# A change to a kernel

A Trainium2 kernel in raw Bass. Each change is traced through the code before it is run; then its result is given, and at the end why.

## The inputs

From the reference program:

~~~python
D_MODEL = 1024
BATCH = 1
SEQ = 512
DEPTH = 2
CTX_LEN = 256
GRID_W = 64
HEAD_DIM = 64
N_MIXERS = 4
GROUP_WIDTH = D_MODEL // N_MIXERS
GROUP_HEADS = GROUP_WIDTH // HEAD_DIM
Q_BLOCK = 128
MLA_NOPE = HEAD_DIM
MLA_ROPE = HEAD_DIM // 2
MLA_V = HEAD_DIM
MLA_KV_RANK = D_MODEL // 8
SWA_KV_HEADS = GROUP_HEADS // 2
SWA_WINDOW = 128
SWA_BLOCK = 128
NA_KH = 8
NA_KW = 16
NA_QB_W = 16
NA_KB_W = NA_QB_W + NA_KW
RET_CHUNK = 128
PEER_HEADS = 8
PEER_NKEYS = 128
PEER_EXPERTS = PEER_NKEYS * PEER_NKEYS
PEER_TOPK = 16
PEER_DKEY = 256
PEER_TOKEN_BLOCK = 128
ADA_CHUNKS = 6
ROPE_BASE = 10000.0
EPS = 1e-6
NEG_INF = -1e30
IN_SPLITS = (
    GROUP_HEADS * (MLA_NOPE + MLA_ROPE),
    MLA_KV_RANK,
    MLA_ROPE,
    GROUP_HEADS * HEAD_DIM,
    SWA_KV_HEADS * HEAD_DIM,
    SWA_KV_HEADS * HEAD_DIM,
    GROUP_WIDTH,
    GROUP_WIDTH,
    GROUP_WIDTH,
    GROUP_WIDTH,
    GROUP_WIDTH,
    GROUP_WIDTH,
    GROUP_WIDTH,
    GROUP_WIDTH,
)
def setup_inputs(seed: int = 0) -> dict:
    key = jax.random.key(seed)
    ks = jax.random.split(key, 26)
    f32 = jnp.float32
    L, D, H = DEPTH, D_MODEL, GROUP_HEADS
    nrm = lambda k, shape, s: jax.random.normal(k, shape, f32) * s
    gain = lambda k, shape: 1.0 + 0.02 * jax.random.normal(k, shape, f32)
    decay0 = jnp.asarray(np.log(2.0 ** (5 + np.arange(H)) - 1.0), f32)
    return {
        "x": nrm(ks[0], (BATCH, SEQ, D), 1.0),
        "c": nrm(ks[1], (BATCH, D), 1.0),
        "ctx": nrm(ks[2], (BATCH, CTX_LEN, D), 1.0),
        "c_ctx": nrm(ks[3], (D,), 1.0),
        "ada_w": nrm(ks[4], (L, D, ADA_CHUNKS * D), 0.5 * D ** -0.5),
        "ada_b": nrm(ks[5], (L, ADA_CHUNKS * D), 0.01),
        "norm_mix_g": gain(ks[6], (L, D)),
        "w_in": nrm(ks[7], (L, D, IN_WIDTH), D ** -0.5),
        "mla_kv_norm_g": gain(ks[8], (L, MLA_KV_RANK)),
        "mla_w_ukv": nrm(ks[9], (L, MLA_KV_RANK, H * (MLA_NOPE + MLA_V)), MLA_KV_RANK ** -0.5),
        "swa_sink": nrm(ks[10], (L, H), 0.5),
        "na_rpb": nrm(ks[11], (L, H, 2 * NA_KH - 1, 2 * NA_KW - 1), 0.1),
        "ret_decay_f": decay0 + nrm(ks[12], (L, H), 0.1),
        "ret_decay_b": decay0 + nrm(ks[13], (L, H), 0.1),
        "ret_gn_f": gain(ks[14], (L, GROUP_WIDTH)),
        "ret_gn_b": gain(ks[15], (L, GROUP_WIDTH)),
        "mix_beta": gain(ks[16], (L, D)),
        "w_out": nrm(ks[17], (L, D, D), D ** -0.5),
        "norm_ffn_g": gain(ks[18], (L, D)),
        "peer_wq": nrm(ks[19], (L, D, PEER_HEADS * PEER_DKEY), D ** -0.5),
        "peer_k1": nrm(ks[20], (L, PEER_NKEYS, PEER_DKEY // 2), (PEER_DKEY // 2) ** -0.5),
        "peer_k2": nrm(ks[21], (L, PEER_NKEYS, PEER_DKEY // 2), (PEER_DKEY // 2) ** -0.5),
        "peer_u": nrm(ks[22], (L, PEER_EXPERTS, D), D ** -0.5),
        "peer_v": nrm(ks[23], (L, PEER_EXPERTS, D), 0.5),
        "final_norm_g": gain(ks[24], (D,)),
    }
def setup_inputs(seed=0):
    import zlib
    import numpy as np
    out = dict(_drawn_inputs(seed))
    spreads = {}
    factors = {'ada_b': 2.798,
     'norm_mix_g': 4.054,
     'mla_kv_norm_g': 8.0,
     'swa_sink': 8.0,
     'na_rpb': 8.0,
     'ret_gn_f': 7.492,
     'ret_gn_b': 7.307,
     'mix_beta': 5.813,
     'norm_ffn_g': 24.704,
     'final_norm_g': 8.216}
    for name, (base, spread) in spreads.items():
        noise = np.random.default_rng([zlib.crc32(name.encode()), seed]).standard_normal(out[name].shape)
        drawn = base * np.exp(spread * noise) if base else spread * noise
        out[name] = jnp.asarray(drawn.astype(out[name].dtype))
    for name, factor in factors.items():
        out[name] = (out[name] * factor).astype(out[name].dtype)
    return out
~~~

## The kernel

This version passes the check below. Parts that the changes do not touch are left out, as marked.

~~~python
from contextlib import ExitStack
import numpy as np
import concourse.bass as bass
from concourse import mybir
F32 = mybir.dt.float32
U32 = mybir.dt.uint32
ALU = mybir.AluOpType
ACT = mybir.ActivationFunctionType
AX = mybir.AxisListType.X
P = 128
D = 1024
KD = D // P
LAYERS = 2
NCTX, NLAT = 256, 512
TILES = (NCTX + NLAT) // P
CT = NCTX // P
TOK = NCTX + NLAT
HEADS, HD = 4, 64
GW = HEADS * HD
MLA_QK = 96
GRID = 64
ROWS = NLAT // GRID
NA_PITCH = 48
IN_WIDTH = 3104
C_QCKV, C_KR, C_SWA, C_NAQK, C_NAV_RQ, C_RKV, C_GATE = 0, 512, 544, 1056, 1568, 2080, 2592
IN_CHUNKS = (C_QCKV, C_SWA, C_NAQK, C_NAV_RQ, C_RKV, C_GATE)
CH = 512
GROUP_K = 4
WRING = 3
ADA_CHUNKS = 6 * D // CH
PH, NKEYS, TOPK = 8, 128, 16
SLOTS = PH * TOPK
EXPERTS = NKEYS * NKEYS
EPS = 1e-6
NEG = -1e30
MLA_SCALE = float(MLA_QK) ** -0.5
UVRING = 11
BATCH = 4
def col_starts():
    first = np.clip(np.arange(4) * 16 - 8, 0, GRID - 16)
    return [int(v) for v in np.minimum(first, GRID - 32)]
def na_mask():
    out = np.zeros((4, P, ROWS, 32), np.float32)
    p = np.arange(P)
    for j, cb in enumerate(col_starts()):
        q = 16 * j + 8 * (p // HD) + p % 8
        cs = np.clip(q - 8, 0, GRID - 16)[:, None]
        k = cb + np.arange(32)[None, :]
        ok = (k >= cs) & (k < cs + 16)
        out[j] = np.where(ok, 0.0, NEG)[:, None, :]
    return out.reshape(4, P, ROWS, 4, 8).transpose(0, 1, 3, 2, 4).reshape(4, P, 256)
def constants():
# ... lines 53 to 55 left out
    pos = np.zeros((P, 2, P), np.float32)
# ... lines 57 to 63 left out
    def rope(dim):
        quarter = dim // 4
        inv = np.float32(10000.0) ** (-np.arange(quarter, dtype=np.float32) / np.float32(quarter))
        ang = (grid[:, :, None] * inv.astype(np.float32)).astype(np.float32)
        both = np.stack([np.cos(ang), np.sin(ang)], 1).astype(np.float32)
        return both.reshape(NLAT // P, P, 4 * quarter).transpose(1, 0, 2)
    return {
# ... lines 71 to 77 left out
        "c_iota": np.tile(np.arange(TOPK, dtype=np.float32), (P, 1)),
    }
class Chain:
    def __init__(self, eng, sem):
        self.eng, self.sem, self.n = eng, sem, 0
    def __call__(self, ins):
        self.n += 1
        ins.then_inc(self.sem, 1)
        self.eng.wait_ge(self.sem, self.n)
def attention_items(kind, layer):
    items = []
    for t in range(CT if layer == LAYERS - 1 else 0, TILES):
        for h in range(HEADS):
            if t < CT:
                spans = [(0, NCTX)]
            elif kind == "mla":
                spans = [(0, TOK)]
            elif kind == "swa":
                lo, hi = max(t - 1, CT), min(t + 2, TILES)
                spans = [(0, NCTX), (lo * P, (hi - lo) * P)]
            else:
                spans = [(0, NCTX), (NCTX + ROWS * col_starts()[t - CT], 256)]
            items.append((t, h, spans))
    return items
def first_layer_counts():
    c = {}
    for value, names in (
        (TILES, "c0 c0r c1 c1r c4 c4e c5 c5d c5e ckn ckr cks kd qe qt rke rkt sqe sqt u vme vmm "
                "ge gx gr gv oc inner pfb ro ry rye ryt topk stg xa xf"),
        (2 * TILES, "op og xo"),
        (4, "c2 c2e c3 c3e"),
        (HEADS, "kn kne qd qdt"),
        (1, "cd cke ckq ckt dabs dex dln kr krc kre krr krt krz kte lg kd8 st"),
        (2 * HEADS, "dt dtm"),
        (2 * PH, "fq fqe fs fse"),
        (ADA_CHUNKS, "mps mrow"),
        (4 * HEADS, "nb"),
        (16 * 2, "nt rtab gt gt2"),
        (16 * 8, "small"),
        (TILES - CT, "rope rop2"),
        (CT + 7, "vne vnt"),
        (16 * ADA_CHUNKS // 2, "ms0 ms1 ab0 ab1"),
        (TILES * SLOTS, "dg em"),
        (TILES * SLOTS // BATCH, "dot gel"),
    ):
        for name in names.split():
            c[name] = value
    for r in range(UVRING):
        c[f"uv{r}"] = 16 * TILES * slot_uses(r)
    return c
def slot_uses(r):
    return (SLOTS - 1 - r) // UVRING + 1
def att_base(kind, layer):
    per = [HEADS * TILES, HEADS * (TILES - CT)]
    return 3 * per[0] * layer + ("mla", "swa", "na").index(kind) * per[layer]
def nb_(which, layer):
    return 2 * TILES * layer + TILES * which
def width(spans):
    return sum(w for _, w in spans)
def build(nc, a, out):
    ctx = ExitStack()
    with ctx:
        def sb(name, shape, dt=F32):
            return ctx.enter_context(nc.sbuf_tensor(name, shape, dt))
        sems = {}
        def S(name):
            if name not in sems:
                sems[name] = ctx.enter_context(nc.semaphore(name))
            return sems[name]
# ... lines 147 to 160 left out
        iota = sb("iota", [P, TOPK])
        cT = sb("cT", [P, KD, 2])
        cE = sb("cE", [P, KD, 2])
        eps = sb("eps", [P, 1])
        stat = sb("stat", [P, 4, 8])
        att = sb("att", [P, 6, 32])
        idx = sb("idx", [P, TILES, SLOTS], U32)
        gts = sb("gts", [P, TILES, SLOTS])
        X_WORDS = 95 * 256
        X = sb("X", [P, X_WORDS])
        ps = ctx.enter_context(nc.psum_tensor("ps", [P, 8, 512], F32))
        def view(at, shape, dt=None):
            n = int(np.prod(shape))
            assert at + n <= X_WORDS, (at, shape)
            v = X[:, at:at + n]
            if dt is not None:
                v = v.bitcast(dt)
            if len(shape) == 2:
                v = v.rearrange("p (a b) -> p a b", b=shape[1])
            elif len(shape) == 3:
                v = v.rearrange("p (a b c) -> p a b c", b=shape[1], c=shape[2])
            elif len(shape) == 4:
                v = v.rearrange("p (a b c d) -> p a b c d", b=shape[1], c=shape[2], d=shape[3])
            return v
        K = 256
# ... lines 186 to 196 left out
        pfb = view(75 * K, [2, 2, HEADS * P]); kd = view(83 * K, [2, 2, GW])
        on = view(87 * K, [2, 2 * GW]); osq = view(91 * K, [2 * GW]); gn = view(93 * K, [2 * GW])
        tabs = view(42 * K, [4, D]); gbc = view(58 * K, [D]); hrow = view(62 * K, [2, D]); junk = view(70 * K, [D])
        mrow = view(87 * K, [2, CH]); adab = view(91 * K, [2, CH])
        ptab = sb("ptab", [P, 2 * P + 8 + P])
        krrow = view(69 * K, [TILES, MLA_QK])
        rsm = sb("rsm", [P, 64])
        sc = view(0, [TILES, 2 * PH, NKEYS]); qTb = view(48 * K, [2, TOK])
        tk = view(54 * K, [2, NKEYS]); v12 = view(55 * K, [2 * PH, TOPK]); i12 = view(56 * K, [2 * PH, TOPK], U32)
        cand = view(57 * K, [PH, TOPK, TOPK]); cand2 = view(65 * K, [TOPK * TOPK])
        oh = view(66 * K, [SLOTS, TOPK]); top = view(74 * K, [PH, TOPK]); pos = view(75 * K, [PH, TOPK], U32)
        pab = view(76 * K, [2, SLOTS], U32); pabf = view(77 * K, [2, SLOTS]); i12f = view(78 * K, [2 * PH, TOPK])
        sel = view(79 * K, [2, SLOTS]); gx = view(80 * K, [2, SLOTS]); gs = view(81 * K, [2, PH]); sh2 = view(82 * K, [SLOTS], U32)
        uvr = view(0, [UVRING, 2 * D])
        hflat = hT[:, :, :].rearrange("p a b -> p (a b)")
        h2 = yT[:, :, :].rearrange("p a b -> p (a b)").rearrange("p (t d) -> p t d", d=D)
        xt = hflat[:, 0:D]; gjunk = hflat[:, D:2 * D]; gtab = hflat[:, 2 * D:4 * D].rearrange("p (a b) -> p a b", b=D)
        dg = hflat[:, 4 * D:5 * D].rearrange("p (a b) -> p a b", b=P)
        small = hflat[:, 5 * D:6 * D]
        adot = small[:, 0:SLOTS]; agel = small[:, SLOTS:2 * SLOTS]
        gstage = small[:, 2 * SLOTS:3 * SLOTS]; istage = small[:, 3 * SLOTS:4 * SLOTS].bitcast(U32)
        counts = first_layer_counts()
        def B(name, layer):
            return counts[name] if layer else 0
        mods = nc.dram_tensor("mods", (LAYERS, 2, 6 * D), F32, kind="Internal").ap()
        block = ctx.enter_context(nc.Block())
        LAST = LAYERS - 1
        first_out = [0, CT]
        @block.sync
        def _(sp):
            sp.dma_start(cT[:, :, :], a["c"]).then_inc(S("in"), 16)
            sp.dma_start(ident[:, :], a["c_ident"]).then_inc(S("in"), 16)
            sp.dma_start(xs[:, 0:CT, :], a["ctx"].rearrange("(t p) d -> p t d", p=P)).then_inc(S("in"), 16)
# ... lines 230 to 236 left out
            for L in range(LAYERS):
# ... lines 238 to 244 left out
                for w, col, name, count, split in stream:
                    for half in range(2):
# ... lines 247 to 250 left out
                        src = w.rearrange("(k p) n -> p k n", p=P)[:, k0:k0 + GROUP_K, col:col + CH]
                        sp.dma_start(wring[:, g % WRING, :, :], src).then_inc(S(f"w{g % WRING}"), 16)
                        if split and half == 0:
                            halves += 1
                            done.append(("w_half", halves))
                        else:
                            done.append((name, B(name, L) + count))
            for t in range(TILES - CT):
                sp.wait_ge(S("fin"), t + 1)
                sp.dma_start(out[t * P:(t + 1) * P, :], xs[:, CT + t, :]).then_inc(S("out"), 16)
            sp.wait_ge(S("out"), 16 * (TILES - CT))
        @block.tensor
        def _(pe):
            pe.wait_ge(S("in"), 16 * 9)
            wg = [0]
            def take(n=2):
                g = wg[0]
                for i in range(n):
                    pe.wait_ge(S(f"w{(g + i) % WRING}"), 16 * ((g + i) // WRING + 1))
                wg[0] += n
                return g
            def wsl(g, k, c0, c1):
                return wring[:, (g + k // GROUP_K) % WRING, k % GROUP_K, c0:c1]
# ... lines 274 to 287 left out
            for L in range(LAYERS):
# ... lines 289 to 302 left out
                def norm_transposes(tag, tiles, rows):
                    for i, t in enumerate(tiles):
                        pe.wait_ge(S("n_h"), nb_(tag, L) + i + 1)
                        if i >= 2:
                            pe.wait_ge(S("n_hT"), nb_(tag, L) + i - 1)
                        else:
                            pe.wait_ge(S("mrow"), B("mrow", L) + ADA_CHUNKS)
                        for k in range(KD):
                            m = pe.transpose(ps[:, 2 * (i % 2) + k // 4, (k % 4) * P:(k % 4 + 1) * P],
                                             rows(i, t)[:, k * P:(k + 1) * P], ident[:, :])
                        m.then_inc(S("n_ht"), 1)
# ... lines 314 to 373 left out
                def attention(kind):
                    ab = att_base(kind, L)
                    items = attention_items(kind, L)
                    N = len(items)
                    if kind == "mla":
                        pe.wait_ge(S("krc"), B("krc", L) + 1)
                    def ops(t, h):
                        if kind == "mla":
                            return qm[0:MLA_QK, h, :], km[0:MLA_QK, h, :]
                        r0 = HD * (h // 2) if kind == "swa" else HD * (h % 2)
                        b = h % 2 if kind == "swa" else h // 2
                        q, k = (sq, sk) if kind == "swa" else (nq, nk)
                        return q[r0:r0 + HD, b, :], k[r0:r0 + HD, 0 if kind == "swa" else b, :]
# ... lines 387 to 402 left out
                    def turn(i):
                        w = width(items[i][2])
                        pe.wait_ge(S("a_exp"), ab + i + 1)
                        if i >= 1:
                            pe.wait_ge(S("a_pt"), ab + i)
                        for b in range(w // P):
                            m = pe.transpose(ps[:, 4 + b // 4, (b % 4) * P:(b % 4 + 1) * P],
                                             pr[:, i % 2, b * P:(b + 1) * P], ident[:, :])
                        m.then_inc(S("a_t"), 1)
# ... lines 412 to 435 left out
                    def turn_y(j):
                        pe.wait_ge(S("a_y"), ab + HEADS * (j + 1))
                        for b in range(2):
                            m = pe.transpose(ps[:, 7, b * P:(b + 1) * P], yr[:, j % 2, b * P:(b + 1) * P], ident[:, :])
                        m.then_inc(S("a_yt"), 1)
# ... lines 441 to 533 left out
                pe.wait_ge(S("rye"), B("rye", L) + len(tiles))
# ... lines 535 to 582 left out
        def _(act):
# ... lines 584 to 586 left out
            for L in range(LAYERS):
# ... lines 588 to 600 left out
                def norm(tag, tiles, part, rows):
                    for q in range(2):
                        act.wait_ge(S(f"ms{q}"), B(f"ms{q}", L) + 16 * (ADA_CHUNKS // 2))
                    for s in range(2):
                        for w, c in ((0, part + 1), (1, part)):
                            act.dma_start(tabs[:, 2 * s + w, :], mods[L, s:s + 1, c * D:(c + 1) * D].partition_broadcast(P).rearrange("a b c -> a (b c)")).then_inc(S("n_tab"), 16)
                    g = a["norm_mix_g"] if part == 0 else a["norm_ffn_g"]
                    act.dma_start(gbc, g[L:L + 1, :].partition_broadcast(P).rearrange("a b c -> a (b c)")).then_inc(S("n_tab"), 16)
                    for i, t in enumerate(tiles):
                        if i:
                            act.wait_ge(S("n_sq"), nb_(tag, L) + i)
                        nc.scalar.activation(junk, xs[:, t, :], ACT.Square, accum_out=stat[:, 0, t:t + 1]).then_inc(S("n_sq"), 1)
                    act.wait_ge(S("n_sq"), nb_(tag, L) + len(tiles))
                    act.wait_ge(S("eps"), 1)
                    t0 = tiles[0]
                    nc.scalar.activation(stat[:, 1, t0:TILES], stat[:, 0, t0:TILES], ACT.Sqrt, scale=1.0 / D, bias=eps[:, 0:1]).then_inc(S("n_rt"), 1)
                    for i, t in enumerate(tiles):
                        act.wait_ge(S("n_ht"), nb_(tag, L) + i + 1)
                        b = 2 * (i % 2)
                        nc.scalar.activation(hT[:, :, t * P:(t + 1) * P],
                                             ps[:, b:b + 2, :].rearrange("p a (k q) -> p (a k) q", q=P), ACT.Copy).then_inc(S("n_hT"), 1)
# ... lines 622 to 625 left out
                def q_out(t):
                    act.wait_ge(S("qt"), B("qt", L) + t + 1)
                    nc.scalar.activation(qm[0:MLA_QK, :, t * P:(t + 1) * P],
                                         ps[0:MLA_QK, 6 + t % 2, :].rearrange("p (h q) -> p h q", q=P), ACT.Copy).then_inc(S("qe"), 1)
# ... lines 630 to 648 left out
                def sq_out(t):
                    act.wait_ge(S("sqt"), B("sqt", L) + t + 1)
                    nc.scalar.activation(sq[:, :, t * P:(t + 1) * P], ps[:, 6 + t % 2, 0:2 * P].rearrange("p (b q) -> p b q", q=P), ACT.Copy, scale=0.125)
                    nc.scalar.activation(sk[:, 0, t * P:(t + 1) * P], ps[:, 6 + t % 2, 2 * P:3 * P], ACT.Copy).then_inc(S("sqe"), 1)
# ... lines 653 to 665 left out
                def attention(kind):
                    ab = att_base(kind, L)
                    items = attention_items(kind, L)
                    N = len(items)
# ... lines 670 to 699 left out
                def by_strip(x):
                    return x.rearrange("p (s r c) -> p r s c", r=ROWS, c=8)
# ... lines 702 to 748 left out
                for j, t in enumerate(tiles):
# ... lines 750 to 752 left out
                    for b in range(2):
                        m = nc.scalar.activation(yT[:, 6 + b, t * P:(t + 1) * P], ps[:, 6 + j % 2, b * P:(b + 1) * P], ACT.Copy, scale=beta[:, 6 + b:7 + b])
                    m.then_inc(S("rye"), 1)
                for s in range(2):
                    act.dma_start(tabs[:, s, :], mods[L, s:s + 1, 2 * D:3 * D].partition_broadcast(P).rearrange("a b c -> a (b c)")).then_inc(S("gt"), 16)
                act.wait_ge(S("xo"), B("xo", L) + 2 * len(tiles))
                norm(1, tiles, 3, None)
                for j in range(2 * PH):
                    act.wait_ge(S("fq"), B("fq", L) + j + 1)
                    if j >= 2:
                        act.wait_ge(S("fs"), B("fs", L) + j - 1)
                    if lo == 0:
                        nc.scalar.activation(qTb[:, j % 2, 0:NCTX], ps[:, 2 * (j % 2) + 1, 0:256], ACT.Copy)
                    nc.scalar.activation(qTb[:, j % 2, NCTX:TOK], ps[:, 2 * (j % 2), :], ACT.Copy).then_inc(S("fqe"), 1)
                for s in range(2):
                    act.dma_start(gtab[:, s, :], mods[L, s:s + 1, 5 * D:6 * D].partition_broadcast(P).rearrange("a b c -> a (b c)")).then_inc(S("gt2"), 16)
                for j, t in enumerate(tiles):
                    act.wait_ge(S("gx"), B("gx", L) + j + 1)
                    nc.scalar.activation(gx[:, 1, :], gx[:, 0, :], ACT.Exp).then_inc(S("ge"), 1)
                with act.Fori(0, len(tiles)) as i:
                    for q in range(SLOTS // BATCH):
                        act.wait_ge(S("dot"), B("dot", L) + (SLOTS // BATCH) * i + q + 1)
                        nc.scalar.activation(agel[:, q * BATCH:(q + 1) * BATCH], adot[:, q * BATCH:(q + 1) * BATCH], ACT.Gelu).then_inc(S("gel"), 1)
            for i, t in enumerate(tiles):
                act.wait_ge(S("layer"), LAYERS)
                nc.scalar.activation(gjunk, xs[:, t, :], ACT.Square, accum_out=stat[:, 0, t:t + 1]).then_inc(S("fsq"), 1)
                act.wait_ge(S("fsq"), i + 1)
            nc.scalar.activation(stat[:, 1, CT:TILES], stat[:, 0, CT:TILES], ACT.Sqrt, scale=1.0 / D, bias=eps[:, 0:1]).then_inc(S("frt"), 1)
        @block.vector
        def _(v):
# ... lines 783 to 788 left out
            for L in range(LAYERS):
# ... lines 790 to 798 left out
                def norm(tag, tiles, rows, free):
                    v.wait_ge(S("n_tab"), 16 * 5 * (2 * L + tag + 1))
                    for s in range(2):
                        link(v.scalar_tensor_tensor(tabs[:, 2 * s, :], tabs[:, 2 * s, :], 1.0, gbc, ALU.add, ALU.mult))
                    v.wait_ge(S("n_rt"), 2 * L + tag + 1)
                    t0 = tiles[0]
                    link(v.reciprocal(stat[:, 2, t0:TILES], stat[:, 1, t0:TILES]))
                    for i, t in enumerate(tiles):
                        s = 0 if t < CT else 1
                        r = rows(i, t)
                        if free and i >= 2:
                            v.wait_ge(S("n_ht"), nb_(tag, L) + i - 1)
                        link(v.scalar_tensor_tensor(r, xs[:, t, :], stat[:, 2, t:t + 1], tabs[:, 2 * s, :], ALU.mult, ALU.mult))
                        v.tensor_tensor(r, r, tabs[:, 2 * s + 1, :], ALU.add).then_inc(S("n_h"), 1)
                norm(0, range(TILES), lambda i, t: hrow[:, i % 2, :], True)
                def rope(x1, x2, cos, sin, tmp):
                    v.tensor_tensor(tmp[0], x1, cos, ALU.mult)
                    v.tensor_tensor(tmp[1], x2, sin, ALU.mult)
                    v.tensor_tensor(tmp[2], x1, sin, ALU.mult)
                    link(v.tensor_tensor(tmp[3], x2, cos, ALU.mult))
                    v.tensor_tensor(x1, tmp[0], tmp[1], ALU.subtract)
                    return v.tensor_tensor(x2, tmp[2], tmp[3], ALU.add)
# ... lines 821 to 853 left out
                def attention(kind):
                    ab = att_base(kind, L)
                    items = attention_items(kind, L)
                    N = len(items)
# ... lines 858 to 972 left out
                        v.tensor_tensor(o, po, rsm[:, 4:12].unsqueeze(2).to_broadcast([P, 8, HD]), ALU.subtract).then_inc(S("oc"), 1)
# ... lines 974 to 980 left out
                        v.tensor_tensor(on[:, q % 2, 0:GW], on[:, q % 2, 0:GW], on[:, q % 2, GW:2 * GW], ALU.add).then_inc(S("ry"), 1)
                v.wait_ge(S("gt"), B("gt", L) + 32)
                for c in range(2):
                    for i, t in enumerate(tiles):
# ... lines 985 to 989 left out
                        v.tensor_tensor(xs[:, t, c * CH:(c + 1) * CH], xs[:, t, c * CH:(c + 1) * CH], hrow[:, q % 2, 0:CH], ALU.add).then_inc(S("xo"), 1)
                v.wait_ge(S("xo"), B("xo", L) + 2 * len(tiles))
                norm(1, tiles, lambda i, t: h2[:, t, :], False)
                for j in range(2 * PH):
                    v.wait_ge(S("fs"), B("fs", L) + j + 1)
                    b = 4 + 2 * (j % 2)
                    v.tensor_copy(sc[:, lo:TILES, j, :], ps[:, b:b + 2, :].rearrange("p a (t q) -> p (a t) q", q=P)[:, lo:TILES, :]).then_inc(S("fse"), 1)
                v.wait_ge(S("fse"), B("fse", L) + 2 * PH)
                for j, t in enumerate(tiles):
                    for q in range(2 * PH):
                        s = sc[:, t, q, :]
                        link(v.max(v12[:, q, 0:8], s))
                        v.max_index(i12[:, q, 0:8], v12[:, q, 0:8], s)
                        link(v.match_replace(tk[:, q % 2, :], v12[:, q, 0:8], s, -3e38))
                        link(v.max(v12[:, q, 8:16], tk[:, q % 2, :]))
                        last = v.max_index(i12[:, q, 8:16], v12[:, q, 8:16], tk[:, q % 2, :])
                    link(last)
                    v4 = v12.rearrange("p (h w) k -> p h w k", w=2)
                    link(v.tensor_tensor(cand, v4[:, :, 0, :].unsqueeze(3).to_broadcast([P, PH, TOPK, TOPK]),
                                         v4[:, :, 1, :].unsqueeze(2).to_broadcast([P, PH, TOPK, TOPK]), ALU.add))
                    link(v.tensor_copy(i12f, i12))
                    for h in range(PH):
                        s = cand[:, h, :, :].rearrange("p a b -> p (a b)")
                        link(v.max(top[:, h, 0:8], s))
                        v.max_index(pos[:, h, 0:8], top[:, h, 0:8], s)
                        link(v.match_replace(cand2, top[:, h, 0:8], s, -3e38))
                        link(v.max(top[:, h, 8:16], cand2))
                        last = v.max_index(pos[:, h, 8:16], top[:, h, 8:16], cand2)
                    link(last)
                    pf = pos.rearrange("p h k -> p (h k)")
                    v.tensor_single_scalar(pab[:, 0, :], pf, 4, ALU.logical_shift_right)
                    link(v.tensor_single_scalar(pab[:, 1, :], pf, 15, ALU.bitwise_and))
                    link(v.tensor_copy(pabf, pab))
                    i4 = i12f.rearrange("p (h w) k -> p h w k", w=2)
                    for w in range(2):
                        link(v.tensor_tensor(oh, pabf[:, w, :].unsqueeze(2).to_broadcast([P, SLOTS, TOPK]),
                                             iota[:, :].unsqueeze(1).to_broadcast([P, SLOTS, TOPK]), ALU.is_equal))
                        oh4 = oh.rearrange("p (h k) a -> p h k a", h=PH)
                        link(v.tensor_tensor(oh4, oh4, i4[:, :, w, :].unsqueeze(2).to_broadcast([P, PH, TOPK, TOPK]), ALU.mult))
                        link(v.reduce_sum(sel[:, w, :], oh, AX))
                    link(v.tensor_scalar(sel[:, 0, :], sel[:, 0, :], float(NKEYS), float(L * EXPERTS), ALU.mult, ALU.add))
                    link(v.tensor_tensor(sel[:, 0, :], sel[:, 0, :], sel[:, 1, :], ALU.add))
                    v.tensor_copy(idx[:, t, :], sel[:, 0, :])
                    v.tensor_tensor(gx[:, 0, :].rearrange("p (h k) -> p h k", k=TOPK), top, top[:, :, 0:1].to_broadcast([P, PH, TOPK]), ALU.subtract).then_inc(S("gx"), 1)
                    v.wait_ge(S("ge"), B("ge", L) + j + 1)
                    g3 = gx[:, 1, :].rearrange("p (h k) -> p h k", k=TOPK)
                    link(v.reduce_sum(gs[:, 0, :], g3, AX))
                    link(v.reciprocal(gs[:, 1, :], gs[:, 0, :]))
                    v.tensor_tensor(gts[:, t, :].rearrange("p (h k) -> p h k", k=TOPK), g3, gs[:, 1, :].unsqueeze(2).to_broadcast([P, PH, TOPK]), ALU.mult).then_inc(S("topk"), 1)
                v.wait_ge(S("topk"), B("topk", L) + len(tiles))
                v.wait_ge(S("gt2"), B("gt2", L) + 32)
                NQ = SLOTS // BATCH
                def tile_body(i, s):
                    t = i + lo
                    v.tensor_copy(istage[:, :], idx[:, bass.ds(t, 1), :].rearrange("p a b -> p (a b)"))
                    v.tensor_copy(gstage[:, :], gts[:, bass.ds(t, 1), :].rearrange("p a b -> p (a b)"))
                    v.tensor_copy(xt, h2[:, bass.ds(t, 1), :].rearrange("p a b -> p (a b)")).then_inc(S("stg"), 1)
                    v.wait_ge(S("stg"), B("stg", L) + i + 1)
                    def diagonals(q):
                        v.wait_ge(S("gel"), B("gel", L) + NQ * i + q + 1)
                        for s_ in range(q * BATCH, (q + 1) * BATCH):
                            if s_ >= 8:
                                v.wait_ge(S("em"), B("em", L) + SLOTS * i + s_ - 7)
                            v.tensor_scalar(dg[:, s_ % 8, :], ident[:, :], agel[:, s_:s_ + 1], gstage[:, s_:s_ + 1], ALU.mult, ALU.mult).then_inc(S("dg"), 1)
                    for q in range(NQ):
                        for s_ in range(q * BATCH, (q + 1) * BATCH):
                            uses = slot_uses(s_ % UVRING)
                            v.wait_ge(S(f"uv{s_ % UVRING}"), B(f"uv{s_ % UVRING}", L) + 16 * uses * i + 16 * (s_ // UVRING + 1))
                            m = v.tensor_tensor_reduce(uvr[:, s_ % UVRING, 0:D], xt, uvr[:, s_ % UVRING, 0:D], 1.0, 0.0, ALU.mult, ALU.add, adot[:, s_:s_ + 1])
                        m.then_inc(S("dot"), 1)
                        if q:
                            diagonals(q - 1)
                    diagonals(NQ - 1)
                    v.wait_ge(S("em"), B("em", L) + SLOTS * i + SLOTS)
                    gj = gjunk.rearrange("p (a b) -> p a b", b=512)
                    v.tensor_tensor(gj, ps[:, 0:2, :], gtab[:, s, :].rearrange("p (a b) -> p a b", b=512), ALU.mult).then_inc(S("xa"), 1)
                    v.wait_ge(S("xa"), B("xa", L) + i + 1)
                    xrow = xs[:, bass.ds(t, 1), :].rearrange("p a b -> p (a b)")
                    v.tensor_tensor(xrow, xrow, gjunk, ALU.add).then_inc(S("xf"), 1)
                    v.wait_ge(S("xf"), B("xf", L) + i + 1)
                if lo == 0:
                    with v.Fori(0, CT) as i:
                        tile_body(i, 0)
                with v.Fori(CT - lo, len(tiles)) as i:
                    tile_body(i, 1)
                v.sem_inc(S("layer"), 1)
            v.wait_ge(S("frt"), 1)
            v.wait_ge(S("fg"), 16)
# ... lines 1078 to 1081 left out
        def _(g):
            for L in range(LAYERS):
# ... lines 1084 to 1088 left out
                def bc(src, k=P):
                    return src.partition_broadcast(k).rearrange("a b c -> a (b c)")
# ... lines 1091 to 1108 left out
                for j in range(4 * HEADS):
# ... lines 1110 to 1113 left out
                    g.tensor_tensor(nbias[:, j % 2, :].rearrange("p (s r c) -> p s r c", r=ROWS, c=8),
                                    rpbt[:, h, :, off:off + 32].rearrange("p r (s c) -> p s r c", c=8),
                                    nmask[:, t, :].rearrange("p (s r c) -> p s r c", r=ROWS, c=8), ALU.add).then_inc(S("nb"), 1)
                g.wait_ge(S("a_yt"), att_base("na", L) // HEADS + TILES - lo)
                g.dma_start(gn, bc(a["ret_gn"][L:L + 1, :])).then_inc(S("rtab"), 16)
                g.dma_start(rtab.rearrange("p a b -> p (a b)"), a["c_ret"]).then_inc(S("rtab"), 16)
                g.wait_ge(S("topk"), B("topk", L) + TILES - lo)
                with g.Fori(0, TILES - lo) as i:
                    g.wait_ge(S("stg"), B("stg", L) + i + 1)
                    g.sem_inc(S("asked"), 1)
                    for s in range(SLOTS):
                        if s >= UVRING:
                            g.wait_ge(S("em"), B("em", L) + SLOTS * i + s - UVRING + 1)
                            g.sem_inc(S("asked"), 1)
                        g.indirect_dma_start(uvr[:, s % UVRING, :], None, a["uv"],
                                             bass.IndirectOffsetOnAxis(ap=istage[:, s:s + 1], axis=0)).then_inc(S(f"uv{s % UVRING}"), 16)
            g.wait_ge(S("layer"), LAYERS)
            g.dma_start(gtab[:, 0, :], bc(a["final_norm_g"])).then_inc(S("fg"), 16)
_KERNEL_OUT = "out_0_dram"
def laid_out(inputs):
    x = {k: np.asarray(v) for k, v in inputs.items()}
    L = LAYERS
# ... lines 1136 to 1156 left out
def program(nc, p):
    a = {k: nc.dram_tensor(f"in_{k}_dram", v.shape, mybir.dt.from_np(v.dtype), kind="ExternalInput").ap() for k, v in p.items()}
    out = nc.dram_tensor(_KERNEL_OUT, (NLAT, D), F32, kind="ExternalOutput").ap()
    build(nc, a, out)
def kernel(**inputs):
    import concourse.bacc as bacc
    from concourse.bass_utils import run_bass_kernel_spmd as run
    p = laid_out(inputs)
    nc = bacc.Bacc("TRN2", target_bir_lowering=False, num_devices=1)
    program(nc, p)
    r = run(nc, [{f"in_{k}_dram": v for k, v in p.items()}], core_ids=[0])
    return r.results[0][_KERNEL_OUT].reshape(1, NLAT, D)
~~~

## The check

Each version is built for the chip and then run in the instruction-level simulator with its race detector on. The run must end, and the outputs must be finite and agree with the reference within bounds. A version can fail by a data race, a semaphore race, a deadlock, NaN or inf, wrong values, a read of memory that it has not written, or a refusal by the build. The simulator fills memory that was never written with NaN and refuses most reads of bytes that still belong to an earlier tile.

## Change 1, to the kernel above

~~~diff
--- before.py
+++ after.py
@@ -34,6 +34,7 @@
 EPS = 1e-6
 NEG = -1e30
 MLA_SCALE = float(MLA_QK) ** -0.5
+GATES_AT = 26
 UVRING = 11
 BATCH = 4
 def col_starts():
@@ -103,7 +104,7 @@
     c = {}
     for value, names in (
         (TILES, "c0 c0r c1 c1r c4 c4e c5 c5d c5e ckn ckr cks kd qe qt rke rkt sqe sqt u vme vmm "
-                "ge gx gr gv oc inner pfb ro ry rye ryt topk stg xa xf"),
+                "ge gx gr gv oc inner pfb ro ry rye ryt topk istg stg xa xf"),
         (2 * TILES, "op og xo"),
         (4, "c2 c2e c3 c3e"),
         (HEADS, "kn kne qd qdt"),
@@ -117,6 +118,8 @@
         (TILES - CT, "rope rop2"),
         (CT + 7, "vne vnt"),
         (16 * ADA_CHUNKS // 2, "ms0 ms1 ab0 ab1"),
+        (16 * PH, "sd0 sd1"),
+        (16 * TILES, "sl"),
         (TILES * SLOTS, "dg em"),
         (TILES * SLOTS // BATCH, "dot gel"),
     ):
@@ -164,9 +167,7 @@
         eps = sb("eps", [P, 1])
         stat = sb("stat", [P, 4, 8])
         att = sb("att", [P, 6, 32])
-        idx = sb("idx", [P, TILES, SLOTS], U32)
-        gts = sb("gts", [P, TILES, SLOTS])
-        X_WORDS = 95 * 256
+        X_WORDS = 101 * 256
         X = sb("X", [P, X_WORDS])
         ps = ctx.enter_context(nc.psum_tensor("ps", [P, 8, 512], F32))
         def view(at, shape, dt=None):
@@ -201,13 +202,13 @@
         ptab = sb("ptab", [P, 2 * P + 8 + P])
         krrow = view(69 * K, [TILES, MLA_QK])
         rsm = sb("rsm", [P, 64])
-        sc = view(0, [TILES, 2 * PH, NKEYS]); qTb = view(48 * K, [2, TOK])
-        tk = view(54 * K, [2, NKEYS]); v12 = view(55 * K, [2 * PH, TOPK]); i12 = view(56 * K, [2 * PH, TOPK], U32)
-        cand = view(57 * K, [PH, TOPK, TOPK]); cand2 = view(65 * K, [TOPK * TOPK])
-        oh = view(66 * K, [SLOTS, TOPK]); top = view(74 * K, [PH, TOPK]); pos = view(75 * K, [PH, TOPK], U32)
-        pab = view(76 * K, [2, SLOTS], U32); pabf = view(77 * K, [2, SLOTS]); i12f = view(78 * K, [2 * PH, TOPK])
-        sel = view(79 * K, [2, SLOTS]); gx = view(80 * K, [2, SLOTS]); gs = view(81 * K, [2, PH]); sh2 = view(82 * K, [SLOTS], U32)
+        qTb = view(48 * K, [2, TOK]); stage = view(54 * K, [2, TOK])
         uvr = view(0, [UVRING, 2 * D])
+        scn = view(88 * K, [2 * PH, NKEYS])
+        tk = view(96 * K, [2, NKEYS]); cand = view(97 * K, [TOPK, TOPK]); cand2 = view(98 * K, [TOPK * TOPK])
+        oh = view(99 * K, [TOPK, TOPK]); v12 = view(100 * K, [2, TOPK]); i12 = view(100 * K + 32, [2, TOPK], U32)
+        i12f = view(100 * K + 64, [2, TOPK]); pos = view(100 * K + 96, [TOPK], U32); pab = view(100 * K + 112, [2, TOPK], U32)
+        pabf = view(100 * K + 144, [2, TOPK]); sel = view(100 * K + 176, [2, TOPK]); gs = view(100 * K + 208, [2, PH])
         hflat = hT[:, :, :].rearrange("p a b -> p (a b)")
         h2 = yT[:, :, :].rearrange("p a b -> p (a b)").rearrange("p (t d) -> p t d", d=D)
         xt = hflat[:, 0:D]; gjunk = hflat[:, D:2 * D]; gtab = hflat[:, 2 * D:4 * D].rearrange("p (a b) -> p a b", b=D)
@@ -215,9 +216,13 @@
         small = hflat[:, 5 * D:6 * D]
         adot = small[:, 0:SLOTS]; agel = small[:, SLOTS:2 * SLOTS]
         gstage = small[:, 2 * SLOTS:3 * SLOTS]; istage = small[:, 3 * SLOTS:4 * SLOTS].bitcast(U32)
+        top = small[:, 4 * SLOTS:5 * SLOTS].rearrange("p (h k) -> p h k", k=TOPK)
+        gx = small[:, 5 * SLOTS:7 * SLOTS].rearrange("p (a b) -> p a b", b=SLOTS)
+        idxn = small[:, 7 * SLOTS:8 * SLOTS].rearrange("p (h k) -> p h k", k=TOPK)
         counts = first_layer_counts()
         def B(name, layer):
             return counts[name] if layer else 0
+        scores_d = nc.dram_tensor("scores", (TILES, P, 2 * PH, NKEYS), F32, kind="Internal").ap()
         mods = nc.dram_tensor("mods", (LAYERS, 2, 6 * D), F32, kind="Internal").ap()
         block = ctx.enter_context(nc.Block())
         LAST = LAYERS - 1
@@ -255,6 +260,13 @@
                             done.append(("w_half", halves))
                         else:
                             done.append((name, B(name, L) + count))
+                lo = first_out[L]
+                for q in range(2):
+                    sp.wait_ge(S(f"sd{q}"), B(f"sd{q}", L) + 16 * PH)
+                sp.dma_start(scn, scores_d[lo]).then_inc(S("sl"), 16)
+                with sp.Fori(0, TILES - lo - 1) as i:
+                    sp.wait_ge(S("topk"), B("topk", L) + i + 1)
+                    sp.dma_start(scn, scores_d[bass.ds(i + lo + 1, 1)].rearrange("t p j n -> p (t j) n")).then_inc(S("sl"), 16)
             for t in range(TILES - CT):
                 sp.wait_ge(S("fin"), t + 1)
                 sp.dma_start(out[t * P:(t + 1) * P, :], xs[:, CT + t, :]).then_inc(S("out"), 16)
@@ -757,22 +769,35 @@
                     act.dma_start(tabs[:, s, :], mods[L, s:s + 1, 2 * D:3 * D].partition_broadcast(P).rearrange("a b c -> a (b c)")).then_inc(S("gt"), 16)
                 act.wait_ge(S("xo"), B("xo", L) + 2 * len(tiles))
                 norm(1, tiles, 3, None)
+                def store_scores(j):
+                    act.wait_ge(S("fse"), B("fse", L) + j + 1)
+                    act.dma_start(scores_d[lo:TILES, :, j, :].rearrange("t p n -> p t n"),
+                                  stage[:, j % 2, lo * P:TOK].rearrange("p (t n) -> p t n", n=NKEYS)).then_inc(S(f"sd{j % 2}"), 16)
                 for j in range(2 * PH):
+                    if j >= 2:
+                        store_scores(j - 2)
                     act.wait_ge(S("fq"), B("fq", L) + j + 1)
                     if j >= 2:
                         act.wait_ge(S("fs"), B("fs", L) + j - 1)
                     if lo == 0:
                         nc.scalar.activation(qTb[:, j % 2, 0:NCTX], ps[:, 2 * (j % 2) + 1, 0:256], ACT.Copy)
                     nc.scalar.activation(qTb[:, j % 2, NCTX:TOK], ps[:, 2 * (j % 2), :], ACT.Copy).then_inc(S("fqe"), 1)
+                store_scores(2 * PH - 2)
+                store_scores(2 * PH - 1)
                 for s in range(2):
                     act.dma_start(gtab[:, s, :], mods[L, s:s + 1, 5 * D:6 * D].partition_broadcast(P).rearrange("a b c -> a (b c)")).then_inc(S("gt2"), 16)
-                for j, t in enumerate(tiles):
-                    act.wait_ge(S("gx"), B("gx", L) + j + 1)
-                    nc.scalar.activation(gx[:, 1, :], gx[:, 0, :], ACT.Exp).then_inc(S("ge"), 1)
-                with act.Fori(0, len(tiles)) as i:
+                act.wait_ge(S("gx"), B("gx", L) + 1)
+                nc.scalar.activation(gx[:, 1, :], gx[:, 0, :], ACT.Exp).then_inc(S("ge"), 1)
+                def expert_gelus(i, ahead):
                     for q in range(SLOTS // BATCH):
                         act.wait_ge(S("dot"), B("dot", L) + (SLOTS // BATCH) * i + q + 1)
                         nc.scalar.activation(agel[:, q * BATCH:(q + 1) * BATCH], adot[:, q * BATCH:(q + 1) * BATCH], ACT.Gelu).then_inc(S("gel"), 1)
+                        if ahead and q == GATES_AT:
+                            act.wait_ge(S("gx"), B("gx", L) + i + 2)
+                            nc.scalar.activation(gx[:, 1, :], gx[:, 0, :], ACT.Exp).then_inc(S("ge"), 1)
+                with act.Fori(0, len(tiles) - 1) as i:
+                    expert_gelus(i, True)
+                expert_gelus(len(tiles) - 1, False)
             for i, t in enumerate(tiles):
                 act.wait_ge(S("layer"), LAYERS)
                 nc.scalar.activation(gjunk, xs[:, t, :], ACT.Square, accum_out=stat[:, 0, t:t + 1]).then_inc(S("fsq"), 1)
@@ -993,56 +1018,59 @@
                 for j in range(2 * PH):
                     v.wait_ge(S("fs"), B("fs", L) + j + 1)
                     b = 4 + 2 * (j % 2)
-                    v.tensor_copy(sc[:, lo:TILES, j, :], ps[:, b:b + 2, :].rearrange("p a (t q) -> p (a t) q", q=P)[:, lo:TILES, :]).then_inc(S("fse"), 1)
+                    if j >= 2:
+                        v.wait_ge(S(f"sd{j % 2}"), B(f"sd{j % 2}", L) + 16 * (j // 2))
+                    v.tensor_copy(stage[:, j % 2, lo * P:TOK], ps[:, b:b + 2, :].rearrange("p a b -> p (a b)")[:, lo * P:TOK]).then_inc(S("fse"), 1)
                 v.wait_ge(S("fse"), B("fse", L) + 2 * PH)
-                for j, t in enumerate(tiles):
-                    for q in range(2 * PH):
-                        s = sc[:, t, q, :]
-                        link(v.max(v12[:, q, 0:8], s))
-                        v.max_index(i12[:, q, 0:8], v12[:, q, 0:8], s)
-                        link(v.match_replace(tk[:, q % 2, :], v12[:, q, 0:8], s, -3e38))
-                        link(v.max(v12[:, q, 8:16], tk[:, q % 2, :]))
-                        last = v.max_index(i12[:, q, 8:16], v12[:, q, 8:16], tk[:, q % 2, :])
+                def choose(h):
+                    for w in range(2):
+                        s = scn[:, 2 * h + w, :]
+                        link(v.max(v12[:, w, 0:8], s))
+                        v.max_index(i12[:, w, 0:8], v12[:, w, 0:8], s)
+                        link(v.match_replace(tk[:, w, :], v12[:, w, 0:8], s, -3e38))
+                        link(v.max(v12[:, w, 8:16], tk[:, w, :]))
+                        last = v.max_index(i12[:, w, 8:16], v12[:, w, 8:16], tk[:, w, :])
                     link(last)
-                    v4 = v12.rearrange("p (h w) k -> p h w k", w=2)
-                    link(v.tensor_tensor(cand, v4[:, :, 0, :].unsqueeze(3).to_broadcast([P, PH, TOPK, TOPK]),
-                                         v4[:, :, 1, :].unsqueeze(2).to_broadcast([P, PH, TOPK, TOPK]), ALU.add))
-                    link(v.tensor_copy(i12f, i12))
-                    for h in range(PH):
-                        s = cand[:, h, :, :].rearrange("p a b -> p (a b)")
-                        link(v.max(top[:, h, 0:8], s))
-                        v.max_index(pos[:, h, 0:8], top[:, h, 0:8], s)
-                        link(v.match_replace(cand2, top[:, h, 0:8], s, -3e38))
-                        link(v.max(top[:, h, 8:16], cand2))
-                        last = v.max_index(pos[:, h, 8:16], top[:, h, 8:16], cand2)
-                    link(last)
-                    pf = pos.rearrange("p h k -> p (h k)")
-                    v.tensor_single_scalar(pab[:, 0, :], pf, 4, ALU.logical_shift_right)
-                    link(v.tensor_single_scalar(pab[:, 1, :], pf, 15, ALU.bitwise_and))
+                    v.tensor_copy(i12f, i12)
+                    link(v.tensor_tensor(cand, v12[:, 0, :].unsqueeze(2).to_broadcast([P, TOPK, TOPK]),
+                                         v12[:, 1, :].unsqueeze(1).to_broadcast([P, TOPK, TOPK]), ALU.add))
+                    s = cand.rearrange("p a b -> p (a b)")
+                    link(v.max(top[:, h, 0:8], s))
+                    v.max_index(pos[:, 0:8], top[:, h, 0:8], s)
+                    link(v.match_replace(cand2, top[:, h, 0:8], s, -3e38))
+                    link(v.max(top[:, h, 8:16], cand2))
+                    link(v.max_index(pos[:, 8:16], top[:, h, 8:16], cand2))
+                    v.tensor_single_scalar(pab[:, 0, :], pos, 4, ALU.logical_shift_right)
+                    link(v.tensor_single_scalar(pab[:, 1, :], pos, 15, ALU.bitwise_and))
                     link(v.tensor_copy(pabf, pab))
-                    i4 = i12f.rearrange("p (h w) k -> p h w k", w=2)
                     for w in range(2):
-                        link(v.tensor_tensor(oh, pabf[:, w, :].unsqueeze(2).to_broadcast([P, SLOTS, TOPK]),
-                                             iota[:, :].unsqueeze(1).to_broadcast([P, SLOTS, TOPK]), ALU.is_equal))
-                        oh4 = oh.rearrange("p (h k) a -> p h k a", h=PH)
-                        link(v.tensor_tensor(oh4, oh4, i4[:, :, w, :].unsqueeze(2).to_broadcast([P, PH, TOPK, TOPK]), ALU.mult))
+                        link(v.tensor_tensor(oh, pabf[:, w, :].unsqueeze(2).to_broadcast([P, TOPK, TOPK]),
+                                             iota[:, :].unsqueeze(1).to_broadcast([P, TOPK, TOPK]), ALU.is_equal))
+                        link(v.tensor_tensor(oh, oh, i12f[:, w, :].unsqueeze(1).to_broadcast([P, TOPK, TOPK]), ALU.mult))
                         link(v.reduce_sum(sel[:, w, :], oh, AX))
                     link(v.tensor_scalar(sel[:, 0, :], sel[:, 0, :], float(NKEYS), float(L * EXPERTS), ALU.mult, ALU.add))
-                    link(v.tensor_tensor(sel[:, 0, :], sel[:, 0, :], sel[:, 1, :], ALU.add))
-                    v.tensor_copy(idx[:, t, :], sel[:, 0, :])
+                    return v.tensor_tensor(idxn[:, h, :], sel[:, 0, :], sel[:, 1, :], ALU.add)
+                def gates_ahead(n_):
                     v.tensor_tensor(gx[:, 0, :].rearrange("p (h k) -> p h k", k=TOPK), top, top[:, :, 0:1].to_broadcast([P, PH, TOPK]), ALU.subtract).then_inc(S("gx"), 1)
-                    v.wait_ge(S("ge"), B("ge", L) + j + 1)
+                    v.wait_ge(S("ge"), B("ge", L) + n_ + 1)
                     g3 = gx[:, 1, :].rearrange("p (h k) -> p h k", k=TOPK)
                     link(v.reduce_sum(gs[:, 0, :], g3, AX))
                     link(v.reciprocal(gs[:, 1, :], gs[:, 0, :]))
-                    v.tensor_tensor(gts[:, t, :].rearrange("p (h k) -> p h k", k=TOPK), g3, gs[:, 1, :].unsqueeze(2).to_broadcast([P, PH, TOPK]), ALU.mult).then_inc(S("topk"), 1)
-                v.wait_ge(S("topk"), B("topk", L) + len(tiles))
+                    link(v.tensor_tensor(gx[:, 0, :].rearrange("p (h k) -> p h k", k=TOPK), g3, gs[:, 1, :].unsqueeze(2).to_broadcast([P, PH, TOPK]), ALU.mult))
+                def indices_out():
+                    v.tensor_copy(istage[:, :], idxn.rearrange("p h k -> p (h k)")).then_inc(S("istg"), 1)
+                v.wait_ge(S("sl"), B("sl", L) + 16)
+                for h in range(PH):
+                    last = choose(h)
+                    link(last) if h < PH - 1 else last.then_inc(S("topk"), 1)
+                v.wait_ge(S("topk"), B("topk", L) + 1)
+                indices_out()
+                gates_ahead(0)
                 v.wait_ge(S("gt2"), B("gt2", L) + 32)
                 NQ = SLOTS // BATCH
-                def tile_body(i, s):
+                def tile_body(i, s, ahead):
                     t = i + lo
-                    v.tensor_copy(istage[:, :], idx[:, bass.ds(t, 1), :].rearrange("p a b -> p (a b)"))
-                    v.tensor_copy(gstage[:, :], gts[:, bass.ds(t, 1), :].rearrange("p a b -> p (a b)"))
+                    v.tensor_copy(gstage[:, :], gx[:, 0, :])
                     v.tensor_copy(xt, h2[:, bass.ds(t, 1), :].rearrange("p a b -> p (a b)")).then_inc(S("stg"), 1)
                     v.wait_ge(S("stg"), B("stg", L) + i + 1)
                     def diagonals(q):
@@ -1051,6 +1079,8 @@
                             if s_ >= 8:
                                 v.wait_ge(S("em"), B("em", L) + SLOTS * i + s_ - 7)
                             v.tensor_scalar(dg[:, s_ % 8, :], ident[:, :], agel[:, s_:s_ + 1], gstage[:, s_:s_ + 1], ALU.mult, ALU.mult).then_inc(S("dg"), 1)
+                    if ahead:
+                        v.wait_ge(S("sl"), B("sl", L) + 16 * i + 32)
                     for q in range(NQ):
                         for s_ in range(q * BATCH, (q + 1) * BATCH):
                             uses = slot_uses(s_ % UVRING)
@@ -1059,6 +1089,18 @@
                         m.then_inc(S("dot"), 1)
                         if q:
                             diagonals(q - 1)
+                        if ahead and q % 3 == 2 and q // 3 < PH:
+                            h = q // 3
+                            last = choose(h)
+                            if h < PH - 1:
+                                link(last)
+                            else:
+                                last.then_inc(S("topk"), 1)
+                                v.wait_ge(S("topk"), B("topk", L) + i + 2)
+                        if ahead and q == GATES_AT + 1:
+                            gates_ahead(i + 1)
+                    if ahead:
+                        indices_out()
                     diagonals(NQ - 1)
                     v.wait_ge(S("em"), B("em", L) + SLOTS * i + SLOTS)
                     gj = gjunk.rearrange("p (a b) -> p a b", b=512)
@@ -1069,9 +1111,10 @@
                     v.wait_ge(S("xf"), B("xf", L) + i + 1)
                 if lo == 0:
                     with v.Fori(0, CT) as i:
-                        tile_body(i, 0)
-                with v.Fori(CT - lo, len(tiles)) as i:
-                    tile_body(i, 1)
+                        tile_body(i, 0, True)
+                with v.Fori(CT - lo, len(tiles) - 1) as i:
+                    tile_body(i, 1, True)
+                tile_body(len(tiles) - 1, 1, False)
                 v.sem_inc(S("layer"), 1)
             v.wait_ge(S("frt"), 1)
             v.wait_ge(S("fg"), 16)
@@ -1117,16 +1160,18 @@
                 g.wait_ge(S("a_yt"), att_base("na", L) // HEADS + TILES - lo)
                 g.dma_start(gn, bc(a["ret_gn"][L:L + 1, :])).then_inc(S("rtab"), 16)
                 g.dma_start(rtab.rearrange("p a b -> p (a b)"), a["c_ret"]).then_inc(S("rtab"), 16)
-                g.wait_ge(S("topk"), B("topk", L) + TILES - lo)
-                with g.Fori(0, TILES - lo) as i:
-                    g.wait_ge(S("stg"), B("stg", L) + i + 1)
+                def gathers(i, first):
+                    g.wait_ge(S("istg"), B("istg", L) + i + 1)
                     g.sem_inc(S("asked"), 1)
                     for s in range(SLOTS):
-                        if s >= UVRING:
+                        if s >= UVRING or not first:
                             g.wait_ge(S("em"), B("em", L) + SLOTS * i + s - UVRING + 1)
                             g.sem_inc(S("asked"), 1)
                         g.indirect_dma_start(uvr[:, s % UVRING, :], None, a["uv"],
                                              bass.IndirectOffsetOnAxis(ap=istage[:, s:s + 1], axis=0)).then_inc(S(f"uv{s % UVRING}"), 16)
+                gathers(0, True)
+                with g.Fori(1, TILES - lo) as i:
+                    gathers(i, False)
             g.wait_ge(S("layer"), LAYERS)
             g.dma_start(gtab[:, 0, :], bc(a["final_norm_g"])).then_inc(S("fg"), 16)
 _KERNEL_OUT = "out_0_dram"
~~~

### Trace

**Step 1. The diff by hunk.**
- `GATES_AT = 26` is added, with new counts `istg` (TILES), `sd0 sd1` (16*PH) and `sl` (16*TILES).
- `idx` and `gts` go, and `X_WORDS` grows from 95K to 101K words (K = 256).
- The `sc` family of views is replaced by `stage` at 54K, `scn` at 88K, and small views from 96K to 101K. `top`, `gx` and `idxn` move into `small`.
- DRAM `scores_d` is added.
- Sync loads `scn`, one tile per trip, under `sl`.
- Scalar stores `stage` under `sd0`/`sd1`, and does the next tile's Exp inside the expert loop.
- Vector: `choose`, `gates_ahead` and `indices_out` are spread through `tile_body`, and the last tile is peeled.
- GpSimd: the waits on `topk` and `stg` become a wait on `istg`. Tiles after the first wait on `em` for all slots.

**Step 2. Views.** `uvr` is 11*2048 = 22528 words = 88K, so it occupies 0..88K. `scn` is 2048 words, 88K..96K. `tk`, `cand`, `cand2` and `oh` take 256 words each, to 100K. The last block ends at 208+16 = 224 of 256. `small` has 1024 words: `adot`, `agel`, `gstage`, `istage`, `top` (slot 4), `gx` (5, 6), `idxn` (7). All are disjoint within FFN use. `idx` and `gts` freed 1536 words, and X grew by 1536. Space is unchanged.

**Step 3. Do `stage` and `scn` overwrite live data?** `stage` (54K..60K) covers `tabs[:,3]` and part of `gbc`. Vector read those in `norm(1)`, and its first stage write follows `fs`, which depends on products of the normalised rows. `scn` covers `on`, `osq` and `gn`, all of them finished before `xo`; the load waits on both `sd`, later still. It also covers `mrow` and `adab`, whose layer 1 writers are in left-out lines, so nothing is claimed there.

**Step 4. The scores path.** Projection j is stored on `sd{j%2}`, so each reaches 16*8 = 128, matching `16 * PH`. Vector reuses `stage[j%2]` after 16*(j//2): for j = 2 that is 16, and for j = 15 it is 112. Each semaphore's next store waits on a later `fse`, which vector raises only after the previous store's full count. Sync waits for both totals, then loads. `sl` gets 1 + 5 = 6 increments of 16 in layer 0, the constant. Trip i of the tile body waits for 16*i+32, the load of tile i+1. Sync reloads only after `topk` i+1, raised by the last read of the old scores. These handoffs close.

**Step 5. Can scalar and vector block each other?** Scalar, after Gelu q = 26, waits for `gx` i+2. Vector at q = 27 raises `dot`, runs `diagonals(26)`, which needs Gelu 26 (already given), then raises `gx` and waits for `ge`. Scalar does the Exp and proceeds to q = 27. Heads are chosen at q = 2, 5, ..., 23, so `top` is complete by then. There is no cycle.

**Step 6. Is `istage` overwritten while gathers still read it?** `indices_out()` comes after the q loop. By then vector has waited on `uv{s%11}` for every slot 0..127 of the tile, so every gather of that tile has landed. The offsets are free. `istg` is i+2 after trip i, and GpSimd waits for i+1. The offsets are sound.

**Step 7. Is each ring slot free when the next tile's gathers write it?** The old code waited for `stg` i+1, which vector raised after the preceding tile's `em` total and `xf`. That wait is gone. The new gates are `istg` and

`g.wait_ge(S("em"), B("em", L) + SLOTS * i + s - UVRING + 1)`

with destination `uvr[:, s % UVRING, :]`. The formula treats slots as one continuous stream, yet the ring index restarts at 0 each tile, and 128 = 11*11 + 7.

For layer 0, i = 1:
- s = 0 waits for em 118, meaning slots 0..117 of tile 0 are consumed. It writes ring 0, last used by slot 121 (121 = 11*11), which needs em 122.
- s = 3 waits for em 121. It writes ring 3, last used by slot 124, which needs em 125.
- s = 6 waits for em 124. Ring 6 was last used by slot 127, which needs em 128.
- s = 7 waits for em 125. Ring 7 was last used by slot 117, which is covered.

Slots 0..6 are each short by four.

**Step 8. Does `istg` cover the missing four?** At q = 31 vector finishes the last dots, so the first half of each ring entry is no longer read. It runs `diagonals(30)` (slots 120..123), then `indices_out()`, and only then `diagonals(31)` (slots 124..127). `diagonals(30)` waits at most for em 123-7 = 116. TensorE is therefore not known to have consumed slot 121 when `istg` rises, and the diagonal for slot 124 need not have been written. GpSimd can issue gather 3 of tile 1 once em is 121, with TensorE's read of ring 3's second half for slot 124 still to come. The reading loop on TensorE is left out, but `em` is by its use here (ring reuse, and `dg` reuse at `s_ - 7`) the count of consumed slots. No other printed wait orders these; `asked` is only incremented by GpSimd, after its waits, and holds nothing back. The full gather row is 2*D words, so the second half is overwritten. This is a write/read conflict on SBUF that nothing orders.

**Step 9. `link` inside `Fori`.** `choose` and `gates_ahead` call `link` in a loop body. If `link` is a `Chain` (its creation is left out), `self.n` is a Python number fixed at build. On the second trip the semaphore already exceeds it, so `wait_ge` passes at once. Then `v.max(v12...)` followed by `v.max_index` has no real wait. The Trainium skill's Vector page says the DRAIN does not make a same-engine read-after-write safe. The older body used `stg`, `xa` and `xf` with `+ i + 1`, which suits this reading. It would bite from tile 1's trip, later than step 8's gap.

**Step 10. Remaining places.** `uv` waits use per-tile uses 12 or 11, unchanged. Rings 0..6 have at most one gather in flight, since vector has consumed the prior count before `istg`. The first gathers overwrite `stage` and `qTb` only after `istg` 1, which follows `sl`, hence both `sd` totals.

**Step 11. Weighing.** The ring conflict between tile 0's last slots and tile 1's first seven gathers rests on printed arithmetic and is met first. The likely fixed `link` counts come one trip later and would mostly show as the same kind of fault. Wrong values are possible consequences, but an unordered access is reported before any comparison. The forecast is a data race on `uvr`.

Verdict before the run: it fails with a data race (chance of passing: 4 in 100).

### Result

The version failed with a data race.

~~~text
RaceCondition: Single-core race (core 0)
WRITE(X) without proper synchronization with prior op READ(X) which is PE instruction #2205, but this WRITE is only synchronized with PE instructions through #2198. The current op is SDMA packets on SWDGE queue 0 (qPoolDynamic) engines 0,1,2,3,4,5,6,7,8,9,10,11,12,13,14,15 (#140 on engine 0).
Prior Instruction I-3488 :  PE Matmult wait:S[dg]>=R[PE_tmp_3485] out=[dt.float32@ps_set:[[4096, 128], [1, 512]]] in=[dt.float32@X_set+1024:[[25856, 128], [1, 512]], dt.float32@hT_set+4224:[[6144, 128], [1, 128]]] start_tensor_calc=False stop_tensor_calc=False tile_size=(128, 128) tile_position=(0, 0) 
Current Instruction I-17335 :  PL DMACopy out=[dt.float32@X_set:[[25856, 128], [1, 2048]]] in=[dt.float32@in_uv_dram_set:[[2048, 32768], [1, 2048]], dt.uint32@hT_set+5504:[[6144, 128], [1, 1]], R[Pool_last_index_17333]] queue=qPoolDynamic mode=Copy oob_is_err=True cce_op=AluOpType.bypass single_packet=False ant_dge_precooked=False  update:S[uv0]+=16
~~~

## Trying a fix

Step 8's fault on ring 0: the gather raising `uv0` overwrites what PE #2205 reads, held only through PE #2198, so `em` needs step 7's true last use. Step 9's likely fault is mended too: `link` in `Fori` gets per-trip counts, 21 * 8 + 7 + 3 = 178.

~~~diff
--- before.py
+++ after.py
@@ -221,4 +221,6 @@
         idxn = small[:, 7 * SLOTS:8 * SLOTS].rearrange("p (h k) -> p h k", k=TOPK)
         counts = first_layer_counts()
+        ahead_links = 21 * PH + PH - 1 + 3
+        counts["ahead_links"] = ahead_links * (TILES - 1)
         def B(name, layer):
             return counts[name] if layer else 0
@@ -1023,5 +1025,5 @@
                     v.tensor_copy(stage[:, j % 2, lo * P:TOK], ps[:, b:b + 2, :].rearrange("p a b -> p (a b)")[:, lo * P:TOK]).then_inc(S("fse"), 1)
                 v.wait_ge(S("fse"), B("fse", L) + 2 * PH)
-                def choose(h):
+                def choose(h, link=link):
                     for w in range(2):
                         s = scn[:, 2 * h + w, :]
@@ -1051,5 +1053,5 @@
                     link(v.tensor_scalar(sel[:, 0, :], sel[:, 0, :], float(NKEYS), float(L * EXPERTS), ALU.mult, ALU.add))
                     return v.tensor_tensor(idxn[:, h, :], sel[:, 0, :], sel[:, 1, :], ALU.add)
-                def gates_ahead(n_):
+                def gates_ahead(n_, link=link):
                     v.tensor_tensor(gx[:, 0, :].rearrange("p (h k) -> p h k", k=TOPK), top, top[:, :, 0:1].to_broadcast([P, PH, TOPK]), ALU.subtract).then_inc(S("gx"), 1)
                     v.wait_ge(S("ge"), B("ge", L) + n_ + 1)
@@ -1071,4 +1073,9 @@
                 def tile_body(i, s, ahead):
                     t = i + lo
+                    made = [0]
+                    def step(ins):
+                        made[0] += 1
+                        ins.then_inc(S("ahead_links"), 1)
+                        v.wait_ge(S("ahead_links"), B("ahead_links", L) + ahead_links * i + made[0])
                     v.tensor_copy(gstage[:, :], gx[:, 0, :])
                     v.tensor_copy(xt, h2[:, bass.ds(t, 1), :].rearrange("p a b -> p (a b)")).then_inc(S("stg"), 1)
@@ -1092,12 +1099,12 @@
                         if ahead and q % 3 == 2 and q // 3 < PH:
                             h = q // 3
-                            last = choose(h)
+                            last = choose(h, step)
                             if h < PH - 1:
-                                link(last)
+                                step(last)
                             else:
                                 last.then_inc(S("topk"), 1)
                                 v.wait_ge(S("topk"), B("topk", L) + i + 2)
                         if ahead and q == GATES_AT + 1:
-                            gates_ahead(i + 1)
+                            gates_ahead(i + 1, step)
                     if ahead:
                         indices_out()
@@ -1166,5 +1173,6 @@
                     for s in range(SLOTS):
                         if s >= UVRING or not first:
-                            g.wait_ge(S("em"), B("em", L) + SLOTS * i + s - UVRING + 1)
+                            back = UVRING if s >= UVRING else SLOTS - UVRING * (slot_uses(s) - 1)
+                            g.wait_ge(S("em"), B("em", L) + SLOTS * i + s - back + 1)
                             g.sem_inc(S("asked"), 1)
                         g.indirect_dma_start(uvr[:, s % UVRING, :], None, a["uv"],
~~~

At tile 1, gathers 0 to 6 now wait for `em` 122 to 128 and gathers 7 to 10 for 118 to 121, each the last use of its ring. Vector raises those counts without waiting for the new gathers, so no cycle forms. The risks are a miscounted 178, one more semaphore with many register waits, and left-out layer 1 writers of `adab` meeting `scn`. The arithmetic is firm, so passing is more likely than not. Chance of passing: 73 in 100.

The patched version passed the check.

The run confirms that the two mends together remove the race. On a chip, where it was not run, the `em` wait orders the same pair. Prefetching stays; gathers 7 to 10 also queue behind gather 6's em 128. The forecast's "Vector raises those counts" is false: vector waits on `em`, which TensorE likely raises in its left-out loop. That `link` needed mending was a guess at left-out lines, which no run tested alone; nothing asserts the hand count 178.

## Why change 1 failed

The rule is from the code: a gather may overwrite a ring entry only once `em` counts that entry's last user. Within a tile that user lies `UVRING` slots back. Across a tile start it lies at s + 11 * (`slot_uses(s)` - 1) in the previous tile. Formerly `stg`, raised after the previous tile's full `em` count, protected tile starts. A chip is exposed too: only a semaphore could hold the gather behind TensorE's read, and the wait in the change is too low.

The trace in hindsight. The trace's forecast was right. Step 7 decided it, and the message shows its case s = 0. Step 8's example with gather 3 is the same fault on another slot, not run.

Step 4 is false in "raised by the last read of the old scores": `topk` is raised by the `idxn` addition, which reads `sel`; the reads of `scn` come earlier in `choose`. The handoff still holds, because the addition comes after them.

Step 9 guessed that `link` is a `Chain`. The patched version takes `link` out of the loop and passed, but no run had the `em` repair alone, so that second fault stays likely. Step 8 rested on TensorE's left-out loop; the message's `wait:S[dg]` matmul supports that reading.

To carry over. When a gather's tile-start wait is replaced by a consumed-slot count, and the ring index restarts each tile while the ring length does not divide the slots per tile, recompute each ring entry's last user in the previous tile. Also check that build-time wait counts advance when their code moves into a hardware loop.
